# A change to a kernel

A Trainium2 kernel in raw Bass. Each change is traced through the code before it is run; then its result is given, and at the end why.

## The inputs

From the reference program:

~~~python
D_MODEL = 1024
BATCH = 1
SEQ = 128
DEPTH = 2
DEC_BATCH = 1
DEC_SEQ = 128
PAST_LEN = 128
GRID_W = 64
N_EVEN = (DEPTH + 1) // 2
N_ODD = DEPTH // 2
MLA_HEADS = 8
QK_NOPE = 64
QK_ROPE = 32
QK_HEAD = QK_NOPE + QK_ROPE
V_HEAD = 64
Q_LORA = 256
KV_LORA = 128
ROPE_THETA = 10000.0
MLA_WIDTH = MLA_HEADS * V_HEAD
SC_GROUPS = 8
SC_WIDTH = D_MODEL // 2
SC_KERNEL = 3
IN0_WIDTH = Q_LORA + KV_LORA + QK_ROPE + 3 * SC_WIDTH
IN0_SPLITS = (Q_LORA, Q_LORA + KV_LORA, Q_LORA + KV_LORA + QK_ROPE,
              Q_LORA + KV_LORA + QK_ROPE + SC_WIDTH, Q_LORA + KV_LORA + QK_ROPE + 2 * SC_WIDTH)
CONF_KERNEL = 31
D_FF = 2816
N_EXPERTS = 8
TOP_K = 2
D_FF_EXPERT = 3584
Q_BLOCK = 128
EPS = 1e-6
kernel_name = "hybrid_mla_shortconv_conformer_moe_dit_step"
~~~

The reference program's inputs, by name, type and shape:

~~~text
x_prompt: float32 [1, 128, 1024]
x_sample: float32 [1, 128, 1024]
cache_ckv: float32 [1, 1, 128, 128]
cache_kpe: float32 [1, 1, 128, 32]
c: float32 [1, 1024]
c_ctx: float32 [1024]
ada_w: float32 [2, 1024, 6144]
ada_b: float32 [2, 6144]
norm_mix: float32 [2, 1024]
norm_ffn: float32 [2, 1024]
w_in: float32 [1, 1024, 1952]
q_a_norm: float32 [1, 256]
w_qb: float32 [1, 256, 768]
kv_a_norm: float32 [1, 128]
w_kvb: float32 [1, 128, 1024]
q_norm: float32 [1, 96]
k_norm: float32 [1, 96]
w_sc: float32 [1, 3, 512]
w_o: float32 [1, 1024, 1024]
ffn_gu: float32 [1, 1024, 5632]
ffn_down: float32 [1, 2816, 1024]
conv_pw1: float32 [1, 1024, 2048]
conv_pw1_b: float32 [1, 2048]
conv_dw: float32 [1, 31, 1024]
conv_dw_b: float32 [1, 1024]
conv_ln_g: float32 [1, 1024]
conv_ln_b: float32 [1, 1024]
conv_pw2: float32 [1, 1024, 1024]
conv_pw2_b: float32 [1, 1024]
router: float32 [1, 1024, 8]
moe_gu: float32 [1, 8, 1024, 7168]
moe_down: float32 [1, 8, 3584, 1024]
~~~

## The kernel

This version passes the check below. Parts that the changes do not touch are left out, as marked.

~~~python
import concourse.bass as bass
from concourse import mybir
from contextlib import ExitStack
F32 = mybir.dt.float32
F32R = mybir.dt.float32r
I32 = mybir.dt.int32
ALU = mybir.AluOpType
ACT = mybir.ActivationFunctionType
AX = mybir.AxisListType.X
P = 128
D = 1024
KT = D // P
KH = KT // 2
TILES = 2
HEADS, NOPE, ROPE, VH = 8, 64, 32, 64
QK = NOPE + ROPE
# ... lines 17 to 21 left out
D_FF, D_FFE, EXPERTS = 2816, 3584, 8
UNIT = 256
UC = UNIT // P
EPS = 1e-6
SCALE = float(QK) ** -0.5
# ... lines 27 to 31 left out
C_ID, C_BEFORE, C_ONES, C_IOTA = 0, P, 2 * P, 3 * P
# ... lines 33 to 36 left out
C_END = C_SUMB + 2 * P
# ... lines 38 to 56 left out
def plan():
# ... lines 58 to 76 left out
    order.extend([("wo", h, kh) for h in (0, 1) for kh in (0, 1)])
# ... lines 78 to 82 left out
    order.extend([("pw2", h, kh) for h in (0, 1) for kh in (0, 1)])
# ... lines 84 to 86 left out
STREAM = {p: n for n, p in enumerate(ORDER)}
DIRECT = [p for p in ORDER if p[0] == "ada"]
SPLIT = [p for p in ORDER if p[0] != "ada"]
NUM = {p: n for n, p in enumerate(SPLIT)}
DNUM = {p: n for n, p in enumerate(DIRECT)}
N_DENSE = len(ORDER)
N_SPLIT = len(SPLIT)
UNITS_E = D_FFE // UNIT
STREAM_E = ffn_stream(UNITS_E)
NUM_E = {p: n for n, p in enumerate(STREAM_E)}
# ... lines 97 to 102 stand in the diff
def build(nc, t, outs):
    ctx = ExitStack()
    with ctx:
        def sb(name, shape, dt=F32, where=None):
            return (where or ctx).enter_context(nc.sbuf_tensor(name, shape, dt))
        ring = ExitStack()
        raw = sb("raw", [P, RAWS, PIECE], where=ring)
# ... lines 110 to 114 left out
        hidH = sb("hidH", [P, KT, TILES * P], F32R)
        hidL = sb("hidL", [P, KT, TILES * P], F32R)
        gate = sb("gate", [P, TILES, D])
        ph = ExitStack()
        upH = sb("upH", [P, 2, UC, TILES * P], F32R, where=ph)
        upL = sb("upL", [P, 2, UC, TILES * P], F32R, where=ph)
        ph.close()
        ph = ExitStack()
        vTpad = sb("vTpad", [P, SCC, TILES, P + 2], where=ph)
        ph.close()
        sb("up_space", [P, 4 * UC * TILES * P])
        const = sb("const", [P, C_END])
# ... lines 127 to 134 left out
        router_w = sb("router_w", [P, KT, EXPERTS])
        ph = ExitStack()
        z0 = sb("z0", [P, TILES, Z0], where=ph)
        kv_lat = sb("kv_lat", [P, 3, KV_LORA], where=ph)
        kpe_c = sb("kpe_c", [P, ROPE], where=ph)
        kv_gain = sb("kv_gain", [P, KV_LORA], where=ph)
        q_gain = sb("q_gain", [P, QK], where=ph)
        k_gain = sb("k_gain", [P, QK], where=ph)
        vals = sb("vals", [P, 3, HEADS, VH], where=ph)
        qT = sb("qT", [QK, TILES, HEADS, P], where=ph)
        kT = sb("kT", [QK, 3, HEADS, P], where=ph)
        work = sb("work", [P, 3 * HEADS * P], where=ph)
        ph.close()
        ph = ExitStack()
        act = sb("act", [P, 2, TILES, UNIT], where=ph)
        ph.close()
        ph = ExitStack()
        ag = sb("ag", [P, 2, TILES, 512], where=ph)
        uT = sb("uT", [P, KT, TILES, P + 2 * PAD], where=ph)
        sg = sb("sg", [P, UC, TILES, P], where=ph)
        sq = sb("sq", [P, KT, TILES * P], where=ph)
        diag = sb("diag", [P, DIAGS, P], where=ph)
        stat = sb("stat", [P, 2, TILES * P], where=ph)
        pw2_b = sb("pw2_b", [1, D], where=ph)
        ph.close()
# ... lines 160 to 176 stand in the diff
        bank = ctx.enter_context(nc.psum_tensor("bank", [P, 8, 512], F32))
        ident = const[:, C_ID:C_ID + P]
        hid4 = hid[:, :, :].rearrange("p k (t n) -> p k t n", t=TILES)
        xhat = hid[:, :, :].rearrange("p k n -> p (k n)").rearrange("p (t d) -> p t d", t=TILES)
        stage = hid[:, :, :].rearrange("p k n -> p (k n)").rearrange("p (w t n) -> p w t n", w=2, t=TILES)
        gbT = gate[:, :, :].rearrange("p t d -> p (t d)")[:, 0:SCC * TILES * P].rearrange(
# ... lines 183 to 191 left out
        def S(name):
            if name not in sems:
                sems[name] = ctx.enter_context(nc.semaphore(name))
            return sems[name]
# ... lines 196 to 204 left out
        def cat(ap):
            return ap.rearrange("p a b -> p (a b)")
# ... lines 207 to 220 left out
        def width(piece):
# ... lines 222 to 225 left out
            if piece[0] == "win" and piece[1] == 0:
                return KH * Z0
            return PIECE
        def gu_parts(w_gu, ff, u, kh):
            v = w_gu.rearrange("(h k p) n -> h p k n", p=P, k=KH)[kh]
            return v[:, :, u * UNIT:(u + 1) * UNIT], v[:, :, ff + u * UNIT:ff + (u + 1) * UNIT]
        def col_part(w, kh, c0, cw):
            return w.rearrange("(h k p) n -> h p k n", p=P, k=KH)[kh][:, :, c0:c0 + cw]
# ... lines 234 to 237 left out
        def _(sp):
            def load(n, piece):
# ... lines 240 to 248 left out
                if kind in ("ffn", "pw1") and piece[1] != "d":
                    w, ff = (t["ffn_gu"][0], D_FF) if kind == "ffn" else (t["conv_pw1"][0], D)
                    dst = w_slot(raw, slot, (KH, 2, UNIT))
                    g, u = gu_parts(w, ff, piece[2], "ab".index(piece[1]))
                    sp.dma_start(dst[:, :, 0, :], g).then_inc(arrived, 16)
                    sp.dma_start(dst[:, :, 1, :], u).then_inc(arrived, 16)
                    return 32
                if kind == "ffn":
                    dst = w_slot(raw, slot, (UC, D))
                    src = t["ffn_down"][0].rearrange("(u c p) n -> u p c n", p=P, c=UC)[piece[2]]
                elif kind == "ada":
                    (l, c), kh = piece[1], piece[2]
                    dst = w_slot(raw, slot, (KH, 512))
                    src = col_part(t["ada_w"][l], kh, c * 512, 512)
                elif kind == "win":
                    c0, cw = W_CHUNK[piece[1]]
                    dst = w_slot(raw, slot, (KH, cw))
                    src = col_part(t["w_in"][0], piece[2], c0, cw)
                elif kind == "qb":
                    dst = w_slot(raw, slot, (2, HEADS * QK))
                    src = t["w_qb"][0].rearrange("(k p) n -> p k n", p=P)
                elif kind == "kvb":
                    dst = w_slot(raw, slot, (1, D))
                    src = t["w_kvb"][0].rearrange("(k p) n -> p k n", p=P)
                else:
                    w = t["w_o"][0] if kind == "wo" else t["conv_pw2"][0]
                    dst = w_slot(raw, slot, (KH, 512))
                    src = col_part(w, piece[2], piece[1] * 512, 512)
                sp.dma_start(dst, src).then_inc(arrived, 16)
# ... lines 278 to 280 left out
            def expert_load(e, first, i, free):
# ... lines 282 to 285 left out
                if kind == "d":
                    src = t["moe_down"][0].rearrange("e (u c p) n -> e u p c n", p=P, c=UC)
                    sp.dma_start(w_slot(raw, slot, (UC, D)), src[bass.ds(e, 1), u]).then_inc(arrived, 16)
                else:
                    kh = "ab".index(kind)
                    v = t["moe_gu"][0].rearrange("e (h k p) n -> e h p k n", p=P, k=KH)[bass.ds(e, 1), kh]
                    dst = w_slot(raw, slot, (KH, 2, UNIT))
                    c0 = u * UNIT
                    sp.dma_start(dst[:, :, 0, :], v[:, :, :, c0:c0 + UNIT]).then_inc(arrived, 16)
                    sp.dma_start(dst[:, :, 1, :], v[:, :, :, D_FFE + c0:D_FFE + c0 + UNIT]).then_inc(arrived, 16)
            def experts(passes):
# ... lines 297 to 308 left out
                with sp.Fori(1 if lead else 0, EXPERTS) as e:
                    for i in range(PER_E):
                        expert_load(e, first, i,
                                    lambda: sp.wait_ge(S("piece_used"), e * PER_E + (split + i - RAWS + 1)))
# ... lines 313 to 327 left out
        def expert_value(first, i):
# ... lines 329 to 331 left out
            passes = (first - N_DENSE) // (EXPERTS * PER_E)
            return slot_total(slot) + passes * EXPERTS * per + within, per
        @block.gpsimd
        def _(pool):
# ... lines 336 to 341 left out
            def gate_bias(i):
                l, c0 = i // 2, (2 if i % 2 == 0 else 5) * D
                src = t["ada_b"][l:l + 1, c0:c0 + D].partition_broadcast(P)
# ... lines 345 to 348 left out
                for tt in range(TILES):
                    pool.dma_start(gate[:, tt, :], src).then_inc(S("gate_bias"), 16)
# ... lines 351 to 366 left out
        def _(a):
            st = Steps(a)
            a.dma_start(const[:, :], t["table"]).then_inc(S("const_in"), 16)
# ... lines 370 to 379 left out
            for name, src in rows.items():
                a.dma_start(prow[ROWS[name]:ROWS[name] + src.shape[0], 0, :], src).then_inc(S("rows_in"), 16)
            a.dma_start(prow[0:96, 1, :], t["ada_b"].rearrange("l (r f) -> (l r) f", f=P)).then_inc(S("rows_in"), 16)
            for half in range(2):
                src = t["conv_dw"][0].rearrange("j (r f) -> (j r) f", f=P)[half * 124:(half + 1) * 124, :]
                a.dma_start(prow[0:124, 2 + half, :], src).then_inc(S("rows_in"), 16)
# ... lines 386 to 394 left out
            def high_part(n, w=PIECE):
# ... lines 396 to 399 left out
                a.activation(high[:, n % SPLITS, 0:w], raw[:, m % RAWS, 0:w], ACT.Copy).then_inc(S("high_ready"), 1)
# ... lines 401 to 457 left out
            def head_transposes_out(i):
                dst = qT[:, i] if i < 2 else kT[:, i - 2]
# ... lines 460 to 463 left out
            def values_out(i):
                b0 = (4, 0, 2)[i]
                a.wait_ge(S("heads_in"), 3 + i)
                src = cat(bank[:, b0:b0 + 2, :]).rearrange("p (h d) -> p h d", h=HEADS)[:, :, NOPE:]
# ... lines 468 to 524 left out
            for u in range(n_units):
# ... lines 526 to 534 left out
                for v in ([u - 1] if u >= 1 else []) + ([u] if u + 1 == n_units else []):
# ... lines 536 to 538 left out
                    src = bank[:, 6, :].rearrange("p (t c n) -> p c t n", t=TILES, c=UC)
                    st.mark(a.activation(upH[:, v % 2].rearrange("p c (t n) -> p c t n", t=TILES), src, ACT.Copy),
# ... lines 541 to 544 left out
            def glu_gate(u):
# ... lines 546 to 548 left out
                for c in range(UC):
                    k = u * UC + c
                    src = bank[:, 4:6, (UC + c) * P:(UC + c + 1) * P]
                    st.mark(a.activation(sg[:, c], src, ACT.Sigmoid,
# ... lines 553 to 562 left out
            for u in range(4):
# ... lines 564 to 568 left out
                for tt in range(TILES):
                    st.mark(a.activation(ag[:, u % 2, tt, :], bank[:, 2 * (u % 2) + tt, :], ACT.Copy), "ag_ready")
# ... lines 571 to 575 left out
            for k in range(DVE_TILES, KT):
                for j in range(TAPS):
# ... lines 578 to 580 left out
                    st.mark(a.activation(diag[:, i % DIAGS, :], ident, ACT.Copy,
# ... lines 582 to 598 left out
            for tt in range(TILES):
                st.mark(a.activation(hidH[:, :, tt * P:(tt + 1) * P], hid4[:, :, tt, :], ACT.Copy), "hid_high")
            named("pw2", 1, 1)
            def first_expert(kind, u):
# ... lines 603 to 606 left out
                a.activation(high[:, m % SPLITS, :], raw[:, n % RAWS, :], ACT.Copy).then_inc(S("high_ready"), 1)
# ... lines 608 to 611 left out
            first_expert("a", 1)
            for tt in range(TILES):
                a.wait_ge(S("tok_T"), tt + 1)
                st.mark(a.activation(tokH[:, tt, :], cat(bank[:, 2 * tt:2 * tt + 2, :]), ACT.Copy), "tok_high")
            a.wait_ge(S("top2_diff"), 1)
            st.mark(a.activation(small[:, 2:4], small[:, 0:2], ACT.Exp), "top2_exp")
# ... lines 618 to 632 stand in the diff
                    value, per = expert_value(first, i)
                    a.wait_ge(S(f"raw_in{n % RAWS}"), e * per + value)
                    a.wait_ge(S("piece_used"), e * PER_E + (m - SPLITS + 1))
                    a.activation(high[:, m % SPLITS, :], raw[:, n % RAWS, :], ACT.Copy).then_inc(S("high_ready"), 1)
                def silu(e, u):
                    a.wait_ge(S("piece_used"), e * PER_E + (split + NUM_E[("b", u)] + 1))
                    a.activation(eact[:, u % 2, :], bank[:, u % 2, 0:UNIT], ACT.Silu).then_inc(S("e_silu"), 1)
                def act_high(e, w):
                    a.wait_ge(S("e_T"), e * UNITS_E + (ge * UNITS_E + w + 1))
                    if w >= 2:
                        a.wait_ge(S("piece_used"), e * PER_E + (split + NUM_E[("d", w - 2)] + 1))
                    a.activation(upH[:, w % 2, :, 0:P], bank[:, 2 + w % 2, 0:UNIT].rearrange(
                        "p (c n) -> p c n", c=UC), ACT.Copy).then_inc(S("e_high"), 1)
                def parts(e, i0, i1, last=True):
                    for i in range(i0, i1):
                        if i < PER_E:
# ... lines 649 to 670 stand in the diff
                            S("out_high"), 1)
                    if not last:
                        parts(e, PER_E + LEAD - 1, PER_E + LEAD, last)
                        silu(e + 1, 0)
# ... lines 675 to 687 stand in the diff
            with a.If(most > P):
                experts(N_DENSE + EXPERTS * PER_E, N_SPLIT + EXPERTS * PER_E, 1)
        @block.vector
        def _(v):
            st = Steps(v)
# ... lines 693 to 698 left out
            def mean_square(i):
                v.wait_ge(S("sum_sq"), 2 * i + 2)
                st.do(v.tensor_scalar(small[:, 0:2], small[:, 16:18], 1.0 / D, EPS, ALU.mult, ALU.add), "ms_ready")
# ... lines 702 to 706 left out
            def gain_scale(i):
# ... lines 708 to 710 left out
                st.do(v.scalar_tensor_tensor(aff[:, :, :], mod[:, l, 2 * w + 1], 1.0, g, ALU.add, ALU.mult),
                      "aff_ready")
            def modulate_context(i):
                l, w = i // 2, i % 2
                v.wait_ge(S("xhat_T"), i + 1)
                for k in range(KT):
                    st.mark(v.tensor_scalar(hid4[:, k, 0, :], bank[:, k // 4, (k % 4) * P:(k % 4 + 1) * P],
                                            aff[:, k, 0:1], mod[:, l, 2 * w, k, 0:1], ALU.mult, ALU.add),
                            "hid_ctx" if k == KT - 1 else "hid_parts")
            def hidden_low(high_count):
                for tt in range(TILES):
                    v.wait_ge(S("hid_high"), high_count + tt + 1)
                    st.mark(v.tensor_tensor(hidL[:, :, tt * P:(tt + 1) * P], hid4[:, :, tt, :],
                                            hidH[:, :, tt * P:(tt + 1) * P].bitcast(F32), ALU.subtract), "hid_low")
# ... lines 725 to 732 left out
            def mod_out(chunk, b):
                l, c = chunk
                v.wait_ge(S("ada_summed"), ada_n[0])
                dst = mod[:, l, {0: 0, 1: 1, 3: 2, 4: 3}[c // 2], (c % 2) * 4:(c % 2) * 4 + 4, :]
                bias = ada_bT[:, l * 48 + c * 4:l * 48 + c * 4 + 4].unsqueeze(2).to_broadcast([P, 4, 2])
                st.do(v.tensor_tensor(dst, bank[:, b, 0:8].rearrange("p (k c) -> p k c", c=2), bias, ALU.add),
                      "ada_out")
            def gate_out(chunk, b):
                c0 = (chunk[1] % 2) * 512
# ... lines 742 to 744 left out
                for tt in range(TILES):
                    dst = gate[:, tt, c0:c0 + 512]
                    st.do(v.tensor_tensor(dst, bank[:, b + tt, :], dst, ALU.add), "ada_out")
            def residual():
                for tt in range(TILES):
                    st.mark(v.tensor_tensor(xhat[:, tt, :], cat(bank[:, 2 + 2 * tt:4 + 2 * tt, :]), gate[:, tt, :],
                                            ALU.mult), "res_part")
                for tt in range(TILES):
                    v.wait_ge(S("res_part"), st.n["res_part"] - 1 + tt)
                    st.mark(v.tensor_tensor(x[:, tt, :], x[:, tt, :], xhat[:, tt, :], ALU.add), "residual")
# ... lines 755 to 761 left out
            for j, chunk in enumerate(ADA_FIRST):
# ... lines 763 to 809 left out
            def heads_in(i):
                dst = heads_raw[:, i % 2]
                if i >= 2:
                    v.wait_ge(S("heads_T"), 2 * (i - 1))
                if i < 2:
# ... lines 815 to 818 left out
                    src = bank[:, 2 * i:2 * i + 2, 0:4 * QK]
                    st.do(v.tensor_copy(dst.rearrange("p (a h) d -> p a (h d)", a=2), src), "heads_in")
                else:
# ... lines 822 to 827 left out
                    src = cat(bank[:, b0:b0 + 2, :]).rearrange("p (h d) -> p h d", h=HEADS)[:, :, 0:NOPE]
# ... lines 829 to 909 left out
            for c in range(SCC):
                for j in range(3):
                    w = par[:, ROWS["w_sc"] + j * SCC + c:ROWS["w_sc"] + j * SCC + c + 1]
                    src = vTpad[:, c, :, j:j + P]
                    dst = hid4[:, 4 + c, :, :]
# ... lines 915 to 953 left out
            for u in range(n_units):
# ... lines 955 to 967 left out
                for w in ([u - 1] if u >= 1 else []) + ([u] if u + 1 == n_units else []):
                    v.wait_ge(S("ffn_high"), w + 1)
                    src = bank[:, 6, :].rearrange("p (t c n) -> p c t n", t=TILES, c=UC)
# ... lines 971 to 995 left out
            def conv_taps(ks, j0, j1):
                for j in range(j0, j1):
                    for k in ks:
                        dst = hid4[:, k, :, :]
                        src = uT[:, k, :, j:j + P]
# ... lines 1001 to 1044 left out
            st.do(v.tensor_scalar(stat[:, 0, :], bank[:, 1, 0:TILES * P], 1.0 / D, EPS, ALU.mult, ALU.add), "ln_part")
# ... lines 1046 to 1072 left out
            iota8 = const[:, C_IOTA:C_IOTA + EXPERTS].unsqueeze(1).to_broadcast([P, TILES, EXPERTS])
            def wide(c0):
                return small[:, c0:c0 + TILES].unsqueeze(2).to_broadcast([P, TILES, EXPERTS])
            def first_of_max(logits, c_max, c_idx, out):
                st.do(v.tensor_reduce(small[:, c_max:c_max + TILES], r(logits), AX, ALU.max), "route_part")
                st.do(v.tensor_tensor(r(EQ), r(logits), wide(c_max), ALU.is_equal), "route_part")
                st.do(v.scalar_tensor_tensor(r(EQ), r(EQ), -float(EXPERTS), iota8, ALU.mult, ALU.add), "route_part")
                st.do(v.tensor_reduce(small[:, c_idx:c_idx + TILES], r(EQ), AX, ALU.min), "route_part")
                st.do(v.tensor_scalar(small[:, c_idx:c_idx + TILES], small[:, c_idx:c_idx + TILES],
                                      float(EXPERTS), None, ALU.add), "route_part")
                st.do(v.tensor_tensor(r(out), iota8, wide(c_idx), ALU.is_equal), "route_part")
            v.wait_ge(S("logits"), 1)
            st.do(v.tensor_copy(r(LG), bank[:, 6, 0:TILES * EXPERTS].rearrange("p (t e) -> p t e", t=TILES)),
                  "route_part")
            first_of_max(LG, 8, 12, MASK1)
            st.do(v.scalar_tensor_tensor(r(LG2), r(MASK1), -3.0e38, r(LG), ALU.mult, ALU.add), "route_part")
            first_of_max(LG2, 10, 12, MASK2)
            st.do(v.tensor_tensor(small[:, 0:2], small[:, 10:12], small[:, 8:10], ALU.subtract), "top2_diff")
            st.do(v.tensor_tensor(r(M), r(MASK1), r(MASK2), ALU.add), "chosen")
            v.wait_ge(S("top2_exp"), 1)
            st.do(v.tensor_scalar(small[:, 4:6], small[:, 2:4], 1.0, None, ALU.add), "route_part")
# ... lines 1094 to 1097 left out
            st.do(v.tensor_tensor(r(G), r(MASK1), r(MASK2), ALU.add), "route_part")
            st.do(v.tensor_copy(route[:, 0:EXPERTS, 2:4].rearrange("p e t -> p t e"), r(G)), "route_part")
# ... lines 1100 to 1102 left out
            pos = bank[:, 6, 0:TILES * EXPERTS].rearrange("p (t e) -> p t e", t=TILES)
            st.do(v.scalar_tensor_tensor(r(POS), pos, 1.0, r(M), ALU.add, ALU.mult), "route_part")
            st.do(v.tensor_scalar(route[:, 0:EXPERTS, 0:2].rearrange("p e t -> p t e"), r(POS), -1.0, None, ALU.add),
                  "route_part")
            st.do(v.tensor_reduce(small[:, 14:15], bank[:, 6, 16:16 + EXPERTS], AX, ALU.max), "route_part")
            st.do(v.tensor_copy(flag[0:1, 0:1], small[0:1, 14:15]), "flag_ready")
            def tokens_low():
                for tt in range(TILES):
                    v.wait_ge(S("tok_high"), tt + 1)
                    st.mark(v.tensor_tensor(tokL[:, tt, :], cat(bank[:, 2 * tt:2 * tt + 2, :]),
                                            tokH[:, tt, :].bitcast(F32), ALU.subtract), "tok_low")
                v.wait_ge(S("tok_T"), TILES)
                v.wait_ge(S("logits"), 1)
                st.do(v.memset(xhat[:, :, :], 0.0), "y_part")
            def experts(first, split, passes):
                ge = passes * EXPERTS
# ... lines 1119 to 1135 stand in the diff
                    v.wait_ge(S("high_ready"), e * PER_E + (m + 1))
                    v.tensor_tensor(low[:, n % RAWS, :], raw[:, n % RAWS, :],
                                    high[:, m % SPLITS, :].bitcast(F32), ALU.subtract).then_inc(S("low_ready"), 1)
                def up(e, u):
                    v.wait_ge(S("e_silu"), e * UNITS_E + (ge * UNITS_E + u + 1))
                    v.tensor_tensor(eact[:, u % 2, :], eact[:, u % 2, :], bank[:, u % 2, UNIT:2 * UNIT],
                                    ALU.mult).then_inc(S("e_act"), 1)
                def act_low(e, w):
                    v.wait_ge(S("e_high"), e * UNITS_E + (ge * UNITS_E + w + 1))
                    v.tensor_tensor(upL[:, w % 2, :, 0:P],
                                    bank[:, 2 + w % 2, 0:UNIT].rearrange("p (c n) -> p c n", c=UC),
                                    upH[:, w % 2, :, 0:P].bitcast(F32), ALU.subtract).then_inc(S("e_low"), 1)
                def parts(e, i0, i1, last=True):
                    for i in range(i0, i1):
                        if i < PER_E:
# ... lines 1151 to 1162 stand in the diff
                    act_low(e, UNITS_E - 1)
                    parts(e, PER_E + 2, PER_E + LEAD - 1, last)
                    v.tensor_copy(gcol[:, :], route[:, bass.ds(e, 1), :].rearrange("p a b -> p (a b)")
                                  ).then_inc(S("gcol_ready"), 1)
                    for h in range(2):
                        v.wait_ge(S("out_high"), e * 2 + (2 * ge + h + 1))
                        v.tensor_tensor(outL[:, h * 512:(h + 1) * 512], bank[:, 4 + h, :],
                                        outH[:, h * 512:(h + 1) * 512].bitcast(F32), ALU.subtract).then_inc(
                                            S("out_low"), 1)
                    if not last:
                        parts(e, PER_E + LEAD - 1, PER_E + LEAD, last)
                        up(e + 1, 0)
                    v.wait_ge(S("gcol_ready"), e + (ge + 1))
                    for tt in range(TILES):
                        for h in range(2):
                            i = 2 * tt + h
                            ys = xhat[:, tt, h * 512:(h + 1) * 512]
                            v.wait_ge(S("scattered"), e * 4 + (4 * ge + i + 1))
                            v.scalar_tensor_tensor(ys, bank[:, 4 + i, :], gcol[:, 2 + tt:3 + tt], ys, ALU.mult,
                                                   ALU.add).then_inc(S("y_part"), 1)
                    v.wait_ge(S("y_part"), e * 4 + (4 * ge + 5))
                pick_of(0)
                if passes:
                    parts(0, 0, LEAD)
                else:
                    tokens_low()
# ... lines 1189 to 1197 stand in the diff
                experts(N_DENSE + EXPERTS * PER_E, N_SPLIT + EXPERTS * PER_E, 1)
            for tt in range(TILES):
                st.do(v.tensor_tensor(xhat[:, tt, :], xhat[:, tt, :], gate[:, tt, :], ALU.mult), "y_gated")
                st.do(v.tensor_tensor(x[:, tt, :], x[:, tt, :], xhat[:, tt, :], ALU.add),
                      "y_ready" if tt == 1 else "y_gated")
        @block.tensor
        def _(pe):
# ... lines 1205 to 1207 left out
            def mm3(out, xh, xl, wh, wl, start, stop):
                pe.matmul(out, xh, wh, start=start, stop=False)
                pe.matmul(out, xh, wl, start=False, stop=False)
                return pe.matmul(out, xl, wh, start=False, stop=stop)
            ada_n, ada_outs = [0], [0]
            def ada_rows(chunk, b):
                for kh in range(2):
                    m = STREAM[("ada", chunk, kh)]
                    pe.wait_ge(S(f"raw_in{m % RAWS}"), arrived_value(m))
                    for k in range(KH):
                        last = pe.matmul(bank[32 * k:32 * k + 32, b, :], cond[:, kh * KH + k, :],
                                         w_slot(raw, m % RAWS, (KH, 512))[:, k, :], start=kh == 0, stop=kh == 1)
# ... lines 1220 to 1224 left out
            def mod_sum(b):
                ada_n[0] += 1
                pe.wait_ge(S("ada4_ready"), ada_n[0])
                for k in range(4):
                    last = pe.matmul(bank[:, b, 2 * k:2 * k + 2], ada4[:, k * P:(k + 1) * P],
                                     const[:, C_SUM2:C_SUM2 + 2], start=True, stop=True)
                st.mark(last, "ada_summed")
                ada_outs[0] += 1
            def gate_sum(b):
                ada_n[0] += 1
                pe.wait_ge(S("ada4_ready"), ada_n[0])
                for tt in range(TILES):
                    last = pe.matmul(bank[:, b + tt, :], const[:, C_SUMB + tt * P:C_SUMB + (tt + 1) * P],
# ... lines 1238 to 1240 left out
            def transpose_x(i):
                pe.wait_ge(S("xhat_ready"), 2 * i + 2)
                for tt in range(TILES):
                    for k in range(KT):
                        last = pe.transpose(bank[:, 2 * tt + k // 4, (k % 4) * P:(k % 4 + 1) * P],
                                            xhat[:, tt, k * P:(k + 1) * P], ident)
                st.mark(last, "xhat_T")
            def linear(pieces, cw, out_bank):
                for kh, piece in enumerate(pieces):
                    n = NUM[piece]
                    taken(n)
                    for k in range(KH):
                        kk = kh * KH + k
                        for tt in range(TILES):
                            sl = slice(tt * P, (tt + 1) * P)
                            last = mm3(bank[:, out_bank(tt), 0:cw], hidH[:, kk, sl], hidL[:, kk, sl],
                                       w_slot(high, n % SPLITS, (KH, cw))[:, k, :],
                                       w_slot(low, low_slot(n), (KH, cw))[:, k, :], kk == 0, kk == KT - 1)
# ... lines 1259 to 1262 left out
            pe.transpose(bank[:, 7, 0:NROWS], prow[0:NROWS, 0, :], ident[0:NROWS, 0:NROWS])
            pe.transpose(bank[:, 6, 0:96], prow[0:96, 1, :], ident[0:96, 0:96])
            for half in range(2):
                last = pe.transpose(bank[:, 6, 96 + half * 124:96 + (half + 1) * 124], prow[0:124, 2 + half, :],
                                    ident[0:124, 0:124])
# ... lines 1268 to 1271 left out
            for j, chunk in enumerate(ADA_FIRST):
# ... lines 1273 to 1382 left out
            for h in range(HEADS):
                for j, src in enumerate((2, 1)):
                    c0 = (h % 2) * 256 + j * P
# ... lines 1386 to 1388 left out
            def prob_T(g):
# ... lines 1390 to 1392 left out
                for m in range(4):
                    if g < 2:
                        src = prob_c[:, 4 * g + m, :]
                    else:
                        hh, j = divmod(4 * (g - 2) + m, 2)
                        src = prob_l[:, hh, j * P:(j + 1) * P]
# ... lines 1399 to 1451 left out
            def gate_up(u, kh, n):
                taken(n)
                for k in range(KH):
                    kk = kh * KH + k
                    for tt in range(TILES):
                        sl = slice(tt * P, (tt + 1) * P)
                        last = mm3(bank[:, tt, :], hidH[:, kk, sl], hidL[:, kk, sl],
                                   w_slot(high, n % SPLITS, (KH, 512))[:, k, :],
                                   w_slot(low, low_slot(n), (KH, 512))[:, k, :], kk == 0, kk == KT - 1)
                last.then_inc(S("piece_used"), 1)
# ... lines 1462 to 1515 left out
            for u in range(4):
                if u >= 2:
                    pe.wait_ge(S("ag_ready"), TILES * (u - 1))
                for kh in range(2):
                    n = NUM[("pw1", "ab"[kh], u)]
                    taken(n)
                    for k in range(KH):
                        kk = kh * KH + k
# ... lines 1524 to 1576 left out
            for k in range(KT):
                last = pe.matmul(bank[:, 0, 0:TILES * P], const[:, C_ONES:C_ONES + P], hid[:, k, :],
# ... lines 1579 to 1581 left out
            for k in range(KT):
                last = pe.matmul(bank[:, 1, 0:TILES * P], const[:, C_ONES:C_ONES + P], sq[:, k, :],
# ... lines 1584 to 1587 left out
            for tt in range(TILES):
                for h in range(2):
                    pe.matmul(bank[:, 2 + 2 * tt + h, :], const[0:1, C_ONES:C_ONES + P],
                              pw2_b[0:1, h * 512:(h + 1) * 512], start=True, stop=False)
            pe.wait_ge(S("hid_low"), 12)
            for h in range(2):
                for kh in range(2):
                    n = NUM[("pw2", h, kh)]
                    taken(n)
                    for k in range(KH):
                        kk = kh * KH + k
                        for tt in range(TILES):
                            sl = slice(tt * P, (tt + 1) * P)
                            last = mm3(bank[:, 2 + 2 * tt + h, :], hidH[:, kk, sl], hidL[:, kk, sl],
                                       w_slot(high, n % SPLITS, (KH, 512))[:, k, :],
                                       w_slot(low, low_slot(n), (KH, 512))[:, k, :], False, kk == KT - 1)
# ... lines 1604 to 1612 left out
            for tt in range(TILES):
                for k in range(KT):
                    last = pe.matmul(bank[:, 6, tt * EXPERTS:(tt + 1) * EXPERTS], hid[:, k, tt * P:(tt + 1) * P],
                                     router_w[:, k, :], start=k == 0, stop=k == KT - 1)
            st.mark(last, "logits")
            for tt in range(TILES):
                for k in range(KT):
                    last = pe.transpose(bank[:, 2 * tt + k // 4, (k % 4) * P:(k % 4 + 1) * P],
                                        hid[:, k, tt * P:(tt + 1) * P], ident)
# ... lines 1622 to 1624 left out
            before = const[:, C_BEFORE:C_BEFORE + P]
            ones = const[:, C_ONES:C_ONES + P]
            pe.matmul(bank[:, 6, 0:EXPERTS], before, rt[:, M, 0], start=True, stop=True)
            pe.matmul(bank[:, 6, EXPERTS:2 * EXPERTS], ones, rt[:, M, 0], start=True, stop=False)
            pe.matmul(bank[:, 6, EXPERTS:2 * EXPERTS], before, rt[:, M, 1], start=False, stop=True)
            pe.matmul(bank[:, 6, 2 * EXPERTS:3 * EXPERTS], ones, rt[:, M, 0], start=True, stop=False)
            st.mark(pe.matmul(bank[:, 6, 2 * EXPERTS:3 * EXPERTS], ones, rt[:, M, 1], start=False, stop=True),
                    "slots")
            ada_read()
            gate_sum(4)
            pe.wait_ge(S("flag_ready"), 1)
# ... lines 1636 to 1669 stand in the diff
                        pe.wait_ge(S("e_low"), e * UNITS_E + (ge * UNITS_E + u - 1))
                    for c in range(UC):
                        last = pe.transpose(bank[:, 2 + u % 2, c * P:(c + 1) * P],
                                            eact[:, u % 2, c * P:(c + 1) * P], ident)
                    last.then_inc(S("e_T"), 1)
                def e_down(e, u):
                    m = split + NUM_E[("d", u)]
                    ready(e, m)
                    pe.wait_ge(S("e_low"), e * UNITS_E + (ge * UNITS_E + u + 1))
                    for c in range(UC):
                        for h in range(2):
                            last = mm3(bank[:, 4 + h, :], upH[:, u % 2, c, 0:P], upL[:, u % 2, c, 0:P],
                                       w_slot(high, m % SPLITS, (UC, D))[:, c, h * 512:(h + 1) * 512],
# ... lines 1683 to 1726 stand in the diff
                experts(N_DENSE + EXPERTS * PER_E, N_SPLIT + EXPERTS * PER_E, 1)
NAMES = ["x_prompt", "x_sample", "cache_ckv", "cache_kpe", "c", "c_ctx", "ada_w", "ada_b", "norm_mix", "norm_ffn",
         "w_in", "q_a_norm", "w_qb", "kv_a_norm", "w_kvb", "q_norm", "k_norm", "w_sc", "w_o", "ffn_gu", "ffn_down",
         "conv_pw1", "conv_pw1_b", "conv_dw", "conv_dw_b", "conv_ln_g", "conv_ln_b", "conv_pw2", "conv_pw2_b",
         "router", "moe_gu", "moe_down"]
def constants():
# ... lines 1733 to 1738 left out
    c[:, C_IOTA:C_IOTA + P] = i[None, :]
# ... lines 1740 to 1742 left out
    for axis, pos in enumerate((i // grid_w, i % grid_w)):
# ... lines 1744 to 1754 left out
def kernel(**inputs):
# ... lines 1756 to 1763 left out
    outs = [nc.dram_tensor(f"out{i}", s, F32, kind="ExternalOutput").ap() for i, s in enumerate(shapes)]
# ... lines 1765 to 1767 left out
~~~

## The check

Each version is built for the chip and then run in the instruction-level simulator with its race detector on. The run must end, and the outputs must be finite and agree with the reference within bounds. A version can fail by a data race, a semaphore race, a deadlock, NaN or inf, wrong values, a read of memory that it has not written, or a refusal by the build. The simulator fills memory that was never written with NaN and refuses most reads of bytes that still belong to an earlier tile.

## Change 1, to the kernel above

~~~diff
--- before.py
+++ after.py
@@ -97,6 +97,7 @@
 PER_E = len(STREAM_E)
 assert PER_E % RAWS == 0 and PER_E % SPLITS == 0
 LEAD = 6
+PAIR = 2
 def ahead(u):
     return 3 * u + 4 if u else LEAD
 W_CHUNK = {0: (0, Z0), 1: (Z0, SC), 2: (Z0 + SC, SC), 3: (Z0 + 2 * SC, SC)}
@@ -160,17 +161,15 @@
         ph = ExitStack()
         tokH = sb("tokH", [P, TILES, D], F32R, where=ph)
         tokL = sb("tokL", [P, TILES, D], F32R, where=ph)
-        slotH = sb("slotH", [P, KT, P], F32R, where=ph)
-        slotL = sb("slotL", [P, KT, P], F32R, where=ph)
         outH = sb("outH", [P, D], F32R, where=ph)
         outL = sb("outL", [P, D], F32R, where=ph)
         eact = sb("eact", [P, 2, UNIT], where=ph)
-        pick = sb("pick", [P, TILES, P], where=ph)
-        pickR = sb("pickR", [P, TILES, P], F32R, where=ph)
-        backR = sb("backR", [P, TILES, P], F32R, where=ph)
+        pick = sb("pick", [P, TILES, PAIR * P], where=ph)
+        pickR = sb("pickR", [P, TILES, PAIR * P], F32R, where=ph)
+        backR = sb("backR", [P, PAIR, TILES, P], F32R, where=ph)
         route = sb("route", [P, EXPERTS, 4], where=ph)
         rt = sb("rt", [P, 16, TILES, EXPERTS], where=ph)
-        ecol = sb("ecol", [P, 4], where=ph)
+        ecol = sb("ecol", [P, PAIR, 4], where=ph)
         gcol = sb("gcol", [P, 4], where=ph)
         flag = sb("flag", [1, 1], I32, where=ph)
         ph.close()
@@ -618,15 +617,14 @@
             def experts(first, split, passes):
                 ge = passes * EXPERTS
                 def picked(e):
-                    a.wait_ge(S("pick_ready"), e + (ge + 1))
-                    a.activation(pickR[:, :, :], pick[:, :, :], ACT.Copy).then_inc(S("pickR_ready"), 1)
-                def gather_out(e):
-                    for part, dst in enumerate((slotH, slotL)):
-                        for kh in range(2):
-                            i = 2 * part + kh
-                            a.wait_ge(S("gathered"), e * 4 + (4 * ge + i + 1))
-                            a.activation(cat(dst[:, kh * KH:(kh + 1) * KH, :]), bank[:, (6, 0)[part] + kh, :],
-                                         ACT.Copy).then_inc(S("slot_ready"), 1)
+                    a.wait_ge(S("pick_ready"), e + (ge + PAIR))
+                    a.activation(pickR[:, :, :], pick[:, :, :], ACT.Copy).then_inc(S("pickR_ready"), PAIR)
+                def gather_out(e, part):
+                    dst = (hidH, hidL)[part]
+                    for q in range(4):
+                        a.wait_ge(S("gathered"), e * 4 + (4 * ge + 4 * part + q + 1))
+                        a.activation(cat(dst[:, 2 * q:2 * q + 2, :]), bank[:, (6, 7, 0, 1)[q], :],
+                                     ACT.Copy).then_inc(S("slot_ready"), 1)
                 def part(e, kind, u):
                     i = NUM_E[(kind, u)]
                     n, m = first + i, split + i
@@ -649,22 +647,25 @@
                             part(e, *STREAM_E[i])
                         elif not last:
                             part(e + 1, *STREAM_E[i - PER_E])
-                def body(e, last):
+                def body(e, which, last):
                     for u in range(1, UNITS_E):
                         parts(e, ahead(u - 1), ahead(u), last)
                         silu(e, u)
                         act_high(e, u - 1)
-                        if u == 5:
-                            a.wait_ge(S("back_T"), e + (ge + 1))
-                            a.activation(cat(backR[:, :, :]), bank[:, 6, 0:TILES * P], ACT.Copy).then_inc(
-                                S("back_ready"), 1)
-                        if u == 7 and not last:
+                        if u == 5 and which == 0:
+                            a.wait_ge(S("back_T"), e + (ge + PAIR))
+                            a.activation(backR[:, :, :, :].rearrange("p w t n -> p (w t n)"), bank[:, 6, :],
+                                         ACT.Copy).then_inc(S("back_ready"), PAIR)
+                        if u == 7 and which == 1 and not last:
                             picked(e + 1)
                     parts(e, ahead(UNITS_E - 1), PER_E + 2, last)
                     act_high(e, UNITS_E - 1)
-                    if not last:
-                        gather_out(e + 1)
-                    parts(e, PER_E + 2, PER_E + LEAD - 1, last)
+                    if which == 1 and not last:
+                        gather_out(e + 1, 0)
+                    parts(e, PER_E + 2, PER_E + LEAD - 2, last)
+                    if which == 1 and not last:
+                        gather_out(e + 1, 1)
+                    parts(e, PER_E + LEAD - 2, PER_E + LEAD - 1, last)
                     for h in range(2):
                         a.wait_ge(S("piece_used"), e * PER_E + (split + PER_E))
                         a.activation(outH[:, h * 512:(h + 1) * 512], bank[:, 4 + h, :], ACT.Copy).then_inc(
@@ -675,13 +676,16 @@
                 if passes:
                     parts(0, 0, LEAD)
                 picked(0)
-                gather_out(0)
+                gather_out(0, 0)
+                gather_out(0, 1)
                 if not passes:
                     parts(0, 3, LEAD)
                 silu(0, 0)
-                with a.Fori(0, EXPERTS - 1) as e:
-                    body(e, False)
-                body(EXPERTS - 1, True)
+                with a.Fori(0, EXPERTS - PAIR - 1, PAIR) as e:
+                    body(e, 0, False)
+                    body(e + 1, 1, False)
+                body(EXPERTS - 2, 0, False)
+                body(EXPERTS - 1, 1, True)
             experts(N_DENSE, N_SPLIT, 0)
             a.wait_ge(S("flag_ready"), 1)
             most = a.value_load(flag[0:1, 0:1], min_val=0, max_val=TILES * P)
@@ -1119,17 +1123,18 @@
                 def pick_of(e):
                     def count(m):
                         return e * 3 + (3 * ge + m)
-                    v.tensor_copy(ecol[:, :], route[:, bass.ds(e, 1), :].rearrange("p a b -> p (a b)")
-                                  ).then_inc(S("ecol_ready"), 1)
+                    v.tensor_copy(ecol[:, :, :], route[:, bass.ds(e, PAIR), :]).then_inc(S("ecol_ready"), 1)
                     v.wait_ge(S("ecol_ready"), count(1))
-                    v.tensor_scalar(ecol[:, 0:2], ecol[:, 0:2], -float(passes * P), None, ALU.add).then_inc(
-                        S("ecol_ready"), 1)
-                    v.wait_ge(S("ecol_ready"), count(2))
-                    v.tensor_scalar(pick[:, 0, :], const[:, C_IOTA:C_IOTA + P], ecol[:, 0:1], None,
-                                    ALU.is_equal).then_inc(S("ecol_ready"), 1)
-                    v.tensor_scalar(pick[:, 1, :], const[:, C_IOTA:C_IOTA + P], ecol[:, 1:2], None,
-                                    ALU.is_equal).then_inc(S("pick_ready"), 1)
-                    v.wait_ge(S("pick_ready"), e + (ge + 1))
+                    v.tensor_scalar(ecol[:, :, 0:2], ecol[:, :, 0:2], -float(passes * P), None, ALU.add).then_inc(
+                        S("ecol_ready"), 2)
+                    v.wait_ge(S("ecol_ready"), count(3))
+                    for w in range(PAIR):
+                        for tt in range(TILES):
+                            last = w == PAIR - 1 and tt == TILES - 1
+                            v.tensor_scalar(pick[:, tt, w * P:(w + 1) * P], const[:, C_IOTA:C_IOTA + P],
+                                            ecol[:, w, tt:tt + 1], None, ALU.is_equal).then_inc(
+                                                S("pick_ready" if last else "ecol_ready"), PAIR if last else 1)
+                    v.wait_ge(S("pick_ready"), e + (ge + PAIR))
                 def part(e, kind, u):
                     i = NUM_E[(kind, u)]
                     n, m = first + i, split + i
@@ -1151,12 +1156,12 @@
                             part(e, *STREAM_E[i])
                         elif not last:
                             part(e + 1, *STREAM_E[i - PER_E])
-                def body(e, last):
+                def body(e, which, last):
                     for u in range(1, UNITS_E):
                         parts(e, ahead(u - 1), ahead(u), last)
                         up(e, u)
                         act_low(e, u - 1)
-                        if u == 5 and not last:
+                        if u == 5 and which == 1 and not last:
                             v.wait_ge(S("back_T"), e + (ge + 1))
                             pick_of(e + 1)
                     parts(e, ahead(UNITS_E - 1), PER_E + 2, last)
@@ -1189,9 +1194,11 @@
                     gate_out(ADA_GATE[3][1], 4)
                     parts(0, 3, LEAD)
                 up(0, 0)
-                with v.Fori(0, EXPERTS - 1) as e:
-                    body(e, False)
-                body(EXPERTS - 1, True)
+                with v.Fori(0, EXPERTS - PAIR - 1, PAIR) as e:
+                    body(e, 0, False)
+                    body(e + 1, 1, False)
+                body(EXPERTS - 2, 0, False)
+                body(EXPERTS - 1, 1, True)
             experts(N_DENSE, N_SPLIT, 0)
             most = v.value_load(flag[0:1, 0:1], min_val=0, max_val=TILES * P)
             with v.If(most > P):
@@ -1636,34 +1643,38 @@
             pe.wait_ge(S("ada4_ready"), ada_n[0])
             def experts(first, split, passes):
                 ge = passes * EXPERTS
-                def gather(e):
-                    pe.wait_ge(S("pickR_ready"), e + (ge + 1))
-                    for part, src in enumerate((tokH, tokL)):
+                def gather(e, part):
+                    src = (tokH, tokL)[part]
+                    if not part:
+                        pe.wait_ge(S("pickR_ready"), e + (ge + PAIR))
+                    for q in range(4):
+                        if not part and q == 2:
+                            pe.wait_ge(S("tok_low"), TILES)
                         if part:
-                            pe.wait_ge(S("tok_low"), TILES)
-                        for kh in range(2):
-                            for k in range(KH):
-                                kk = kh * KH + k
-                                for tt in range(TILES):
-                                    last = pe.matmul(bank[:, (6, 0)[part] + kh, k * P:(k + 1) * P],
-                                                     src[:, tt, kk * P:(kk + 1) * P], pickR[:, tt, :],
-                                                     start=tt == 0, stop=tt == TILES - 1)
-                            last.then_inc(S("gathered"), 1)
+                            pe.wait_ge(S("slot_ready"), e * 4 + (4 * ge + q + 1))
+                        for k in range(2):
+                            kk = 2 * q + k
+                            for tt in range(TILES):
+                                last = pe.matmul(bank[:, (6, 7, 0, 1)[q], k * PAIR * P:(k + 1) * PAIR * P],
+                                                 src[:, tt, kk * P:(kk + 1) * P], pickR[:, tt, :],
+                                                 start=tt == 0, stop=tt == TILES - 1)
+                        last.then_inc(S("gathered"), 1)
                 def ready(e, m):
                     pe.wait_ge(S("low_ready"), e * PER_E + (m + 1))
-                def gate_up(e, u):
+                def gate_up(e, u, which):
                     for kh, kind in enumerate("ab"):
                         m = split + NUM_E[(kind, u)]
                         ready(e, m)
                         for k in range(KH):
                             kk = kh * KH + k
-                            last = mm3(bank[:, u % 2, :], slotH[:, kk, :], slotL[:, kk, :],
+                            last = mm3(bank[:, u % 2, :], hidH[:, kk, which * P:(which + 1) * P], hidL[:, kk, which * P:(which + 1) * P],
                                        w_slot(high, m % SPLITS, (KH, 512))[:, k, :],
                                        w_slot(low, low_slot(m), (KH, 512))[:, k, :], kk == 0, kk == KT - 1)
                         last.then_inc(S("piece_used"), 1)
-                def gate_up_first(e):
-                    pe.wait_ge(S("slot_ready"), e * 4 + (4 * ge + 4))
-                    gate_up(e, 0)
+                def gate_up_first(e, which):
+                    if not which:
+                        pe.wait_ge(S("slot_ready"), e * 4 + (4 * ge + 4 * PAIR))
+                    gate_up(e, 0, which)
                 def e_T(e, u):
                     pe.wait_ge(S("e_act"), e * UNITS_E + (ge * UNITS_E + u + 1))
                     if u >= 2:
@@ -1683,44 +1694,51 @@
                                        w_slot(low, low_slot(m), (UC, D))[:, c, h * 512:(h + 1) * 512],
                                        u == 0 and c == 0, u == UNITS_E - 1 and c == UC - 1)
                     last.then_inc(S("piece_used"), 1)
-                def body(e, last_expert):
+                def body(e, which, last_expert):
                     for u in range(1, UNITS_E):
-                        gate_up(e, u)
+                        gate_up(e, u, which)
                         e_T(e, u - 1)
                         if u == 2:
                             pe.wait_ge(S("y_part"), e * 4 + (4 * ge + 1))
                         if u >= 2:
                             e_down(e, u - 2)
-                        if u == 3:
-                            for tt in range(TILES):
-                                last = pe.transpose(bank[:, 6, tt * P:(tt + 1) * P], pick[:, tt, :], ident)
-                            last.then_inc(S("back_T"), 1)
+                        if u == 3 and not which:
+                            for w in range(PAIR):
+                                for tt in range(TILES):
+                                    c0 = (w * TILES + tt) * P
+                                    last = pe.transpose(bank[:, 6, c0:c0 + P], pick[:, tt, w * P:(w + 1) * P], ident)
+                            last.then_inc(S("back_T"), PAIR)
                     e_T(e, UNITS_E - 1)
-                    if not last_expert:
-                        pe.wait_ge(S("back_ready"), e + (ge + 1))
-                        gather(e + 1)
+                    if which and not last_expert:
+                        gather(e + 1, 0)
                     e_down(e, UNITS_E - 2)
+                    if which and not last_expert:
+                        gather(e + 1, 1)
                     e_down(e, UNITS_E - 1)
                     if not last_expert:
-                        gate_up_first(e + 1)
-                    pe.wait_ge(S("back_ready"), e + (ge + 1))
+                        gate_up_first(e + 1, 1 - which)
+                    if not which:
+                        pe.wait_ge(S("back_ready"), e + (ge + PAIR))
                     pe.wait_ge(S("out_low"), e * 2 + (2 * ge + 2))
                     for tt in range(TILES):
                         for h in range(2):
                             b = 4 + 2 * tt + h
-                            pe.matmul(bank[:, b, :], backR[:, tt, :], outH[:, h * 512:(h + 1) * 512],
+                            pe.matmul(bank[:, b, :], backR[:, which, tt, :], outH[:, h * 512:(h + 1) * 512],
                                       start=True, stop=False)
-                            pe.matmul(bank[:, b, :], backR[:, tt, :], outL[:, h * 512:(h + 1) * 512],
+                            pe.matmul(bank[:, b, :], backR[:, which, tt, :], outL[:, h * 512:(h + 1) * 512],
                                       start=False, stop=True).then_inc(S("scattered"), 1)
                 if passes:
                     pe.wait_ge(S("y_part"), 4 * ge + 1)
-                gather(0)
+                gather(0, 0)
+                gather(0, 1)
                 if not passes:
                     ada_read()
-                gate_up_first(0)
-                with pe.Fori(0, EXPERTS - 1) as e:
-                    body(e, False)
-                body(EXPERTS - 1, True)
+                gate_up_first(0, 0)
+                with pe.Fori(0, EXPERTS - PAIR - 1, PAIR) as e:
+                    body(e, 0, False)
+                    body(e + 1, 1, False)
+                body(EXPERTS - 2, 0, False)
+                body(EXPERTS - 1, 1, True)
             experts(N_DENSE, N_SPLIT, 0)
             most = pe.value_load(flag[0:1, 0:1], min_val=0, max_val=TILES * P)
             with pe.If(most > P):
~~~

### Trace

1. Hunks in order.
 - `PAIR = 2` is added.
 - `slotH`/`slotL` are removed. `pick`, `pickR`, `backR` and `ecol` double.
 - ACT: `picked` copies 256 columns per tile. `gather_out(e, part)` moves banks 6, 7, 0, 1 into `hidH` or `hidL`. `back_T`, `back_ready`, `pick_ready` and `pickR_ready` count in twos. `parts` is cut at `PER_E + LEAD - 2`.
 - Loops become `Fori(0, 5, 2)` plus experts 6 and 7.
 - DVE: `pick_of` fills two experts, on odd experts only.
 - PE: `gather(e, part)` is 256 wide, `gate_up` reads a half of `hidH`/`hidL`, four transposes go to bank 6, and the scatter uses `backR[:, which, tt]`.

2. Loop coverage. `Fori(0, EXPERTS - PAIR - 1, PAIR)` runs e = 0, 2, 4, so bodies 0 to 5 run, then 6 and 7. The three engines agree. SP keeps its per-expert loop, with `piece_used` still one per piece. The largest `pick_of` argument is 6, so `route[:, bass.ds(6, 2), :]` ends at row 8 of 8. In bounds.

3. `ecol_ready`. `pick_of(0)`: copy +1, wait 1; subtract +2, wait 3; three compares +1 each, total 6. `pick_of(2)` starts with `count(1)` = 7, which needs all six plus its own copy. `pick_of(6)` waits 19 after 18. One engine makes every increment and every wait, so no other increment can meet them. Pass 1 adds 3*8 = 24 = 4 pairs * 6. Shapes: `ecol` [P,2,4] against `route` [P,2,4]; scalar `ecol[:, w, tt:tt + 1]` is [P,1]. Legal.

4. `pick_ready` and `pickR_ready`. The last compare adds 2. `picked(0)` waits 2; `picked(2)`, called at e = 1, u = 7, waits 4, supplied by DVE at e = 1, u = 5. The last is `picked(6)`, waiting 8. PE's `gather(2, 0)` waits `pickR_ready` 4. Consistent.

5. Is `pick` overwritten too early? `pick_of(2)` follows `v.wait_ge(S("back_T"), e + (ge + 1))` with e = 1, value 2. `back_T` gains 2 at expert 0, u = 3, after the four transposes. The ACT read of `pick` precedes those, through `pickR_ready`, which PE waited for in `gather(0, 0)`. Ordered.

6. Bank 6 and `backR`. Columns c0 = (2w + tt)*128 fill 512 fp32, exactly one bank; the ACT copy orders them (w t n), matching. These transposes do not accumulate. The bank was last scattered to by the previous expert, and PE waits `y_part` e*4 + 1 at u = 2, before u = 3. `backR` is rewritten at even u = 5, after `back_T`, which follows the odd expert's scatter in PE order; the Trainium skill's page "TensorE: Matmul & The Clock Gate" states matmuls start and end in program order. PE waits `back_ready` e + 2 at the end of the even body, so the odd gather into bank 6 needs no further `back_ready` wait.

7. Gather counts. Part 0 adds 4 to `gathered`, part 1 adds 4: 8 per pair. ACT waits e*4 + 4*part + q + 1: 1..8 for e = 0, 9..16 for e = 2. `slot_ready` gains 8 likewise. Part 1 waits `slot_ready` q + 1 before overwriting each bank, and `gate_up_first(e, 0)` waits 8. The odd expert needs no new wait, since both halves were filled together.

8. PSUM during the gather. Each bank takes two 256-column groups, the second opened after the first has finished, so the `first_mm` clear described in the Trainium skill's "PSUM — Partial Sum Buffer" loses nothing. Banks 0 and 1 at e = 1: units 12 and 13 were read by `silu` and `up`, and `e_T(e, 13)` waits `e_act` for 13. Banks 6 and 7: the `y_part` wait at u = 2 covers the last scatter. At e = 0, banks 0 and 1 hold the token transposes; part 0, q = 2 waits `tok_low` = TILES, and ACT finished `tok_high` before `picked(0)`. `tokL` is first read in part 1, after the same wait.

9. `hidH`/`hidL` as destination. They are allocated in the outer context with shape [P, 8, 256] F32R; `cat(dst[:, 2q:2q+2, :])` is 512 wide, equal to one bank. Column k*256 + w*128 matches `which * P`. Old readers: the pw2 matmuls on PE, and `gate_up(e, 13, 1)` later; both precede the gather on PE, and ACT waits `gathered`. DVE's read of `hidH` in `hidden_low` precedes PE's `hid_low` wait. `xhat` aliases `hid`, not these. Ordered.

10. Deadlock at an odd end? Piece order is fixed by PE use: a0 b0 a1 b1 a2 b2 d0 ... d11 = 39, d12 = 40, d13 = 41; PER_E = 42. ACT does `gather_out(e + 1, 0)`, then pieces 44 and 45, then `gather_out(e + 1, 1)`, then 46. Piece 45 waits until piece 45 - SPLITS is used. PE gets through d13 with only part 0 evacuated, since part 1 waits `slot_ready` of part 0 alone; it then stops at `gate_up_first`. So 45 - SPLITS must be at most 41: SPLITS >= 4. The assert leaves divisors of 42, so 6 or more is safe and 3 would hang (piece 45 would need a0 of the next expert).

11. The values of SPLITS and RAWS are left out. The old order already needs SPLITS >= 3, as piece 46 precedes `out_high`. The new cut fits 6: pieces 44 and 45 would need 38 and 39, already used before d12, while 46 needs 40, just when part 1 comes. `LEAD = 6` points the same way. With 6, `raw` reload at RAWS = 6 has the same bound. No hang is shown.

12. Other waits there. DVE's piece 45 waits only for ACT's piece 45; its 46 waits for ACT after part 1. PE's `e_down(12)` and `e_down(13)` need `e_low`, whose `act_high(13)` precedes `gather_out(e + 1, 0)`. No cycle for SPLITS = 6.

13. Compute increments of 2. The overview in the Trainium skill gives compute semaphores a step of 1; each step of 2 here is one completion, with waits at the post-step values. Whether the builder objects is not printed; a small risk remains.

14. Space and pass 1. Per partition `slotH` and `slotL` free 8 KiB; `pick`, `pickR` and `backR` add 3 KiB and `ecol` 16 bytes. Pass 1 bases: 8 for the pair counters, 32 for `gathered` and `slot_ready`, equal to pass 0 totals. PE waits `y_part` 33 first.

15. Weighing. Every printed counter and operand closes. The riskiest access is ACT writing `hidH` for the next pair while PE still holds earlier experts; `a.wait_ge(S("gathered"), ...)` behind PE's in-order reads closes it. The leftover doubt is SPLITS = 3, which would hang at the first odd end, then the increments of 2. The forecast is a pass.

Verdict before the run: it passes the check (chance of passing: 77 in 100).

### Result

The version passed the check. It also gave the right result on a Trainium2 chip.

## Why change 1 passed

A near version failed with a data race:

~~~text
PsumBankConflict: PSUM bank conflict (core 0): PE WRITE(bank) and the earlier DVE READ(bank) both use PSUM bank 0, partitions 0-31, and nothing orders them: the earlier instruction is DVE instruction #524 and engine PE is only synchronized with DVE instructions through #523.
Prior Instruction I-5673 : DVE TensorTensor wait:S[tok_high]>=1 out=[dt.float32r@tokL_set:[[2048, 128], [1, 1024]]] in=[dt.float32@bank_set:[[4096, 128], [1, 1024]], dt.float32@tokH_set:[[2048, 128], [1, 1024]]] op=AluOpType.subtract  update:S[tok_low]++1
[cut]
~~~

From that version to this one:

~~~diff
--- before.py
+++ after.py
@@ -1646,9 +1646,9 @@
                 def gather(e, part):
                     src = (tokH, tokL)[part]
-                    if part:
-                        pe.wait_ge(S("tok_low"), TILES)
-                    else:
+                    if not part:
                         pe.wait_ge(S("pickR_ready"), e + (ge + PAIR))
                     for q in range(4):
+                        if not part and q == 2:
+                            pe.wait_ge(S("tok_low"), TILES)
                         if part:
                             pe.wait_ge(S("slot_ready"), e * 4 + (4 * ge + q + 1))
~~~

The weak point is part 0 of the first gather. In the kernel before the change, the gather wrote banks 0 and 1 only in part 1, behind `pe.wait_ge(S("tok_low"), TILES)`. The new tuple `(6, 7, 0, 1)[q]` makes part 0 write bank 0 at q = 2 and bank 1 at q = 3. Those banks still hold the token transposes, which `tokens_low` reads through `cat(bank[:, 2 * tt:2 * tt + 2, :])` with tt = 0.

On DVE, `pick_of(0)` comes before `tokens_low()`. The chain `pick_ready`, `pickR_ready` therefore orders PE only behind the picks, likely the message's #523.

In the near version the `tok_low` wait stood under `if part:`, so nothing ordered part 0's write behind the subtract that waits `tok_high` >= 1. The message names that DVE read and bank 0; the PE matmul is cut, likely q = 2. The passing version waits `tok_low` = 2 at `if not part and q == 2`, before either bank is touched. That wait also covers part 1's later read of `tokL`.

The PSUM skill page and the message agree on the rule: two engines must not be unordered on one bank and quadrant. Later pairs reuse banks 0 and 1 behind the `e_act` wait in `e_T`.

The trace in hindsight. The forecast was right. Step 8 decided it: it names the token transposes in banks 0 and 1 and the `tok_low` wait at q = 2, exactly where the near version broke. Step 15 ranks ACT's write of `hidH` as the riskiest access instead; no shown run failed there.

Steps 10 to 12 lean on left-out values: SPLITS, RAWS and the body of `ffn_stream`. The pass excludes the hang at SPLITS = 3, while the value 6 stays a guess. Step 13's doubt is settled: steps of 2 built, simulated and ran on the chip, although the skill overview says compute semaphores increment by 1.

To carry over. When a change makes an earlier phase write PSUM banks that only a later phase wrote before, check that the wait guarding the banks' last reader on another engine has moved ahead of the first new write.
